# A change to a kernel

A Trainium2 kernel in Tile for eight cores. Each change is traced through the code before it is run; then its result is given, and at the end why.

## The inputs

From the reference program:

~~~python
D_MODEL = 2048
BATCH = 1
SEQ = 256
DEPTH = 1
RWKV_WIDTH = 1024
RWKV_HEAD_DIM = 64
RWKV_HEADS = RWKV_WIDTH // RWKV_HEAD_DIM
DECAY_LORA = 64
ICLR_LORA = 64
GN_EPS = 64e-5
MOBA_WIDTH = 1024
MOBA_HEAD_DIM = 64
MOBA_HEADS = MOBA_WIDTH // MOBA_HEAD_DIM
MOBA_BLOCK = 256
MOBA_TOPK = 3
QUERY_CHUNK = 16
RMS_EPS = 1e-6
NEG_INF = -1e30
IN_SPLITS = (RWKV_WIDTH, RWKV_WIDTH, RWKV_WIDTH, RWKV_WIDTH, DECAY_LORA, ICLR_LORA,
             MOBA_WIDTH, MOBA_WIDTH, MOBA_WIDTH, MOBA_WIDTH, D_MODEL, D_MODEL)
IN_COLS = 4 * RWKV_WIDTH + DECAY_LORA + ICLR_LORA + 4 * MOBA_WIDTH + 2 * D_MODEL
kernel_name = "hybrid_rwkv7_moba_gated_block"
_first_inputs = setup_float32
_narrow_inputs = setup_float32
~~~

The reference program's inputs, by name, type and shape, before any split over the cores:

~~~text
x: bfloat16 [1, 256, 2048]
norm_w: bfloat16 [1, 2048]
w_in: bfloat16 [1, 2048, 12416]
mu_r: bfloat16 [1, 1024]
mu_k: bfloat16 [1, 1024]
mu_v: bfloat16 [1, 1024]
mu_w: bfloat16 [1, 64]
mu_a: bfloat16 [1, 64]
w0: bfloat16 [1, 1024]
w_decay_up: bfloat16 [1, 64, 1024]
a0: bfloat16 [1, 1024]
w_iclr_up: bfloat16 [1, 64, 1024]
k_k: bfloat16 [1, 1024]
k_a: bfloat16 [1, 1024]
r_k: bfloat16 [1, 1024]
gn_w: bfloat16 [1, 1024]
gn_b: bfloat16 [1, 1024]
q_norm_w: bfloat16 [1, 64]
k_norm_w: bfloat16 [1, 64]
w_proj_rwkv: bfloat16 [1, 1024, 2048]
w_proj_moba: bfloat16 [1, 1024, 2048]
w_out: bfloat16 [1, 2048, 2048]
~~~

## The kernel

This version passes the check below.

~~~python
import contextlib
import numpy as np
import ml_dtypes
import concourse.bass as bass
import concourse.tile as tile
from concourse import mybir
from concourse.libnrt import (PhysicalAddress, get_dma_mask_from_physical, logical_to_physical_core_id)
ALL8 = ("core_a", "core_b", "hbm")
BF = mybir.dt.bfloat16
F32 = mybir.dt.float32
I32 = mybir.dt.int32
U16 = mybir.dt.uint16
AL = mybir.AluOpType
AF = mybir.ActivationFunctionType
AX = mybir.AxisListType
T = 256
KT = 16
CDEC = float(np.exp(-0.5))
def input_shard_spec():
    spec = {}
    for n in ("mu_r", "mu_k", "mu_v", "w0", "a0", "k_k", "k_a", "r_k", "gn_w", "gn_b"):
        spec[n] = (None, ALL8)
    for n in ("w_decay_up", "w_iclr_up", "w_proj_rwkv", "w_proj_moba", "w_out"):
        spec[n] = (None, None, ALL8)
    return spec
def _consts():
    i = np.arange(128)
    blk = (i[:, None] // 64) == (i[None, :] // 64)
    eye = np.eye(128)
    ii = i % 64
    j = np.arange(64)
    low = (j[None, :] < ii[:, None]) * 1.0
    upp = (j[None, :] > ii[:, None]) * 1.0
    c = [
        eye,
        eye - blk / 64.0,
        blk * 1.0,
        low, upp, low, upp,
        (j[None, :] == ii[:, None]) * 1.0,
        np.zeros((128, 64)),
        (i[:, None] < i[None, :]) * 1.0,
        (i[:, None] <= i[None, :]) * 1.0,
        (i[:, None] <= i[None, :]) * 1.0,
        np.where(i[None, :] > i[:, None], -1e30, 0.0),
    ]
    return np.concatenate(c, axis=1).astype(ml_dtypes.bfloat16)
def kernel(tc, ins, outs):
    nc = tc.nc
    out = outs[0]
    V, S, G, P = nc.vector, nc.scalar, nc.gpsimd, nc.tensor
    pid = nc.sync.partition_id()
    x = ins["x"][0]
    win = ins["w_in"][0].rearrange("(kt p) n -> p kt n", p=128)
    cdram = nc.inline_tensor(_consts(), name="kconsts")
    with (
        tc.sbuf_pool(name="sb", bufs=1) as sb,
        tc.sbuf_pool(name="lv", bufs=3) as lv,
        tc.psum_pool(name="ps", bufs=1) as ps,
    ):
        def st(shape, dt, name):
            return sb.tile(shape, dt, name=name)
        def pmm(shape, name, dt=F32):
            return ps.tile(shape, dt, name=name, tag="mm", bufs=2)
        def pc(shape, name, dt=F32):
            return ps.tile(shape, dt, name=name, tag="c", bufs=2)
        def pt(shape, name, dt=F32):
            return ps.tile(shape, dt, name=name, tag="t", bufs=2)
        yb_loc = st([128, T], BF, "yb_loc")
        yb_all = st([128, 8, T], BF, "yb_all")
        ya_loc = [st([128, 128], BF, f"ya_loc{h}") for h in range(2)]
        ya_all = [st([128, 8, 128], BF, f"ya_all{h}") for h in range(2)]
        m_loc = [st([128, n, 128], BF, f"m_loc{i}") for i, n in enumerate((2, 1, 1))]
        m_all = [st([128, 8, n, 128], BF, f"m_all{i}") for i, n in enumerate((2, 1, 1))]
        o_pieces = {(c, a): (st([128, n], BF, f"o_loc{c}{a}"), st([128, 8, n], BF, f"o_all{c}{a}"))
                    for c, a, n in ((0, 0, 256), (1, 0, 256))}
        shared = [yb_all, *ya_all, *m_all, *(p[1] for p in o_pieces.values())]
        with tc.collective(
            replica_groups=[list(range(8))], shared_outs=[t[:] for t in shared], sems=8
        ) as cc:
            sem_of = dict(zip([id(t) for t in shared], cc.sems))
            def gather(dst, src, pat):
                sem = sem_of[id(dst)]
                inc = cc.remote_dma_broadcast_einops(dst[:], src[:], remote_sem=sem, repeat=pat)
                cc.wait_inc(sem, inc, acquire=[dst[:]])
            warm = st([128, 8], F32, "warm")
            V.memset(warm[:], 0.0)
            zer = st([128, 384], BF, "zer")
            V.memset(zer[:], 0.0)
            rowsA = st([16, 128], BF, "rowsA")
            rowsB = st([8, 128], BF, "rowsB")
            V.memset(rowsB[:], 0.0)
            rowsC = st([8, 128], BF, "rowsC")
            V.memset(rowsC[:], 0.0)
            xs = st([128, 2, 2048], BF, "xs")
            ident = st([128, 128], BF, "ident")
            cst = st([128, 9, 128], BF, "cst")
            cent, ones_b, causal, eye64 = cst[:, 0], cst[:, 1], cst[:, 8], cst[:, 4, 0:64]
            upper, blk64 = cst[:, 5:8].bitcast(U16), cst[:, 2:4].bitcast(U16)
            wup = st([128, 128], BF, "wup")
            early = ("w0", "a0", "mu_l", "mu_k", "k_k", "k_a")
            late = ("mu_r", "r_k", "mu_v", "gn_w", "gn_b", "q_norm_w", "k_norm_w")
            def vrow(eng, n):
                t, i = (rowsB, early.index(n)) if n in early else (rowsC, late.index(n))
                if n in ("q_norm_w", "k_norm_w"):
                    eng.dma_start(out=t[i:i + 1, :].rearrange("p (a b) -> p a b", a=2),
                                  in_=ins[n][0:1, :].unsqueeze(1).broadcast_to([1, 2, 64]))
                elif n == "mu_l":
                    eng.dma_start(out=t[i:i + 1, 0:64], in_=ins["mu_w"][0:1, :])
                    eng.dma_start(out=t[i:i + 1, 64:128], in_=ins["mu_a"][0:1, :])
                else:
                    eng.dma_start(out=t[i:i + 1, :], in_=ins[n][0:1, :])
            def wload(name, base, width, dyn=True, cut=1):
                t = st([128, KT, width], BF, name)
                for i in range(cut):
                    ks = slice(i * KT // cut, (i + 1) * KT // cut)
                    src = win[:, ks, bass.ds(pid * width + base, width)] if dyn else win[:, ks, base:base + width]
                    nc.sync.dma_start(out=t[:, ks], in_=src)
                return t
            S.dma_start(out=rowsA[:], in_=ins["norm_w"][0].rearrange("(a b) -> a b", b=128))
            S.dma_start(out=ident[:], in_=cdram[:, 0:128])
            S.activation(out=warm[:], in_=warm[:], func=AF.Exp)
            for h in range(2):
                for tt in range(2):
                    nc.sync.dma_start(out=xs[:, tt, h * 1024:(h + 1) * 1024],
                                      in_=x[tt * 128:(tt + 1) * 128, h * 1024:(h + 1) * 1024])
            vrow(S, "mu_l")
            for n in ("w0", "a0"):
                vrow(G, n)
            G.dma_start(out=wup[0:64, :], in_=ins["w_decay_up"][0])
            G.dma_start(out=wup[64:128, :], in_=ins["w_iclr_up"][0])
            w_l = st([128, KT, 128], BF, "w_l")
            for h in range(2):
                ks = slice(8 * h, 8 * h + 8)
                nc.sync.dma_start(out=w_l[:, ks], in_=win[:, ks, 4096:4224])
                for n in (("mu_k", "k_k", "k_a"), ())[h]:
                    vrow(nc.sync, n)
            w_k = wload("w_k", 1024, 128, cut=4)
            for n in ("mu_r", "r_k"):
                vrow(nc.sync, n)
            cview = cdram[:, 128:1280].rearrange("p (a b) -> p a b", b=128)
            nc.sync.dma_start(out=cst[:, 0:2], in_=cview[:, 0:2])
            w_gb = st([128, KT, 256], BF, "w_gb")
            for h in range(2):
                ks = slice(8 * h, 8 * h + 8)
                nc.sync.dma_start(out=w_gb[:, ks], in_=win[:, ks, bass.ds(pid * 256 + 10368, 256)])
                for n in (("mu_v", "gn_w"), ("gn_b",))[h]:
                    vrow(nc.sync, n)
            nc.sync.dma_start(out=cst[:, 2:5], in_=cview[:, 2:5])
            for n in ("q_norm_w", "k_norm_w"):
                vrow(nc.sync, n)
            w_r = wload("w_r", 0, 128)
            nc.sync.dma_start(out=cst[:, 5:9], in_=cview[:, 5:9])
            w_v = wload("w_v", 2048, 128)
            w_q = wload("w_q", 4224, 128)
            w_kq = wload("w_kq", 5248, 128)
            w_za = wload("w_za", 3072, 128)
            w_zb = wload("w_zb", 7296, 128)
            w_vq = wload("w_vq", 6272, 128)
            w_ga = wload("w_ga", 8320, 256)
            w_m = st([128, 8, 256], BF, "w_m")
            nc.sync.dma_start(out=w_m[:], in_=ins["w_proj_moba"][0].rearrange("(kt p) n -> p kt n", p=128))
            w_r2 = st([128, 8, 256], BF, "w_r2")
            nc.sync.dma_start(out=w_r2[:], in_=ins["w_proj_rwkv"][0].rearrange("(kt p) n -> p kt n", p=128))
            w_o = st([128, KT, 256], BF, "w_o")
            xo = st([128, 2, 256], BF, "xo")
            def load_wo(h, eng):
                ks = slice(8 * h, 8 * h + 8)
                eng.memset(w_o[0:1, 8 * h, 0:1], 0.0)
                nc.sync.dma_start(out=w_o[:, ks],
                                  in_=ins["w_out"][0].rearrange("(kt p) n -> p kt n", p=128)[:, ks])
            nhalf = st([128, 8], F32, "nhalf")
            V.memset(nhalf[:], -0.5)
            PE, DVE, ACT, POOL = (mybir.EngineType.PE, mybir.EngineType.DVE, mybir.EngineType.Activation,
                                  mybir.EngineType.Pool)
            order = contextlib.ExitStack()
            order.enter_context(tc.manual_schedule(engines={PE, DVE, ACT}))
            head = contextlib.ExitStack()
            head.enter_context(tc.manual_schedule(engines={POOL}))
            X = ps.tile([128, 3, 2, 64], F32, name="X", tag="X", bufs=1)
            for _ in range(11):
                P.matmul(X[:].rearrange("p a b c -> p (a b c)"), lhsT=zer[:, 0:128], rhs=zer[:], start=True,
                         stop=False, skip_group_check=True)
            ones = st([128, 128], F32, "ones")
            G.memset(ones[:], 1.0)
            one = st([128, T], F32, "one")
            G.memset(one[:], 1.0)
            cs = st([128, T + 1], F32, "cs")
            G.memset(cs[:, 0:1], 0.0)
            ss = st([128, 2, 3], F32, "ss")
            G.memset(ss[:, 0, 2:3], 0.0)
            sqj = st([128, 2, 1024], BF, "sqj")
            def sumsq(eng, tt, piece, lo_, hi_, eps=0.0):
                sl = xs[:, tt, lo_:hi_]
                acc_ = ss[:, tt, piece:piece + 1]
                if eng is S:
                    S.activation(out=sqj[:, 0, 0:hi_ - lo_], in_=sl, func=AF.Square, scale=2048 ** -0.5, accum_out=acc_)
                else:
                    V.tensor_tensor_reduce(out=sqj[:, 1, 0:hi_ - lo_], in0=sl, in1=sl, scale=1.0 / 2048, scalar=eps,
                                           op0=AL.mult, op1=AL.add, accum_out=acc_)
            def rsqrt_pool(src, n, scale, eps, name):
                v = st([128, n], F32, f"{name}_v")
                V.tensor_scalar(out=v[:], in0=src, scalar1=scale, scalar2=eps, op0=AL.mult, op1=AL.add)
                r = st([128, n], F32, f"{name}_r")
                G.tensor_tensor(out=r[:], in0=v[:], in1=nhalf[:, 0:n], op=AL.pow)
                return r
            sumsq(V, 0, 0, 0, 1024, 1e-6)
            sumsq(S, 1, 0, 0, 1024)
            vpsA = pc([128, 16], "vpsA", BF)
            P.transpose(out=vpsA[:], in_=rowsA[:], identity=ident[0:16, 0:16])
            gv = st([128, 16], F32, "gv")
            V.tensor_copy(out=gv[:], in_=vpsA[:])
            hT = [None] * KT
            def pz(shape, name, dt=F32):
                return ps.tile(shape, dt, name=name, tag="Z", bufs=1)
            TPS = (pc, pmm, pt, pt, pc, pz, pc, pt)
            def transposed(q, eng, between=None):
                tp = TPS[q]([128, 2, T], f"tp{q}", BF)
                for tt in range(2):
                    for j in range(2):
                        kt = q * 2 + j
                        P.transpose(out=tp[:, j, tt * 128:(tt + 1) * 128], in_=xs[:, tt, kt * 128:(kt + 1) * 128],
                                    identity=ident[:])
                ht = st([128, 2, T], BF, f"hT{q}")
                if eng is S:
                    for j in range(2):
                        S.activation(out=ht[:, j], in_=tp[:, j], func=AF.Copy,
                                     scale=gv[:, 2 * q + j:2 * q + j + 1])
                        if between and not j:
                            between()
                else:
                    for j in range(2):
                        V.tensor_scalar(out=ht[:, j], in0=tp[:, j], scalar1=gv[:, 2 * q + j:2 * q + j + 1],
                                        scalar2=None, op0=AL.mult)
                hT[2 * q:2 * q + 2] = [ht[:, 0], ht[:, 1]]
            sumsq(S, 0, 1, 1024, 2048)
            sumsq(S, 1, 1, 1024, 1536)
            transposed(0, V)
            sumsq(V, 1, 2, 1536, 2048, 1e-6)
            for q, eng in ((1, V), (2, V), (3, S), (4, V)):
                transposed(q, eng)
            vx = st([128, 2], F32, "vx")
            G.tensor_tensor(out=vx[:], in0=ss[:, :, 0], in1=ss[:, :, 2], op=AL.add)
            G.tensor_tensor(out=vx[:], in0=vx[:], in1=ss[:, :, 1], op=AL.add)
            rstd = st([128, 2], F32, "rstd")
            G.tensor_tensor(out=rstd[:], in0=vx[:], in1=nhalf[:, 0:2], op=AL.pow)
            dgs = [st([128, 128], F32, f"dg{tt}") for tt in range(2)]
            transposed(5, S, lambda: S.activation(out=dgs[0][:], in_=ident[:], func=AF.Copy, scale=rstd[:, 0:1]))
            V.tensor_scalar(out=dgs[1][:], in0=ident[:], scalar1=rstd[:, 1:2], scalar2=None, op0=AL.mult)
            transposed(6, S)
            def proj(w, name, c0=0, alloc=pmm):
                acc = alloc([128, T], name)
                for kt in range(KT):
                    P.matmul(acc[:], lhsT=w[:, kt, c0:c0 + 128], rhs=hT[kt], start=kt == 0, stop=kt == KT - 1)
                    yield
                return acc
            def proj_tok(w, name):
                acc = pmm([128, 2, 128], name)
                for kt in range(KT):
                    for tt in range(2):
                        P.matmul(acc[:, tt], lhsT=hT[kt][:, tt * 128:(tt + 1) * 128], rhs=w[:, kt],
                                 start=kt + tt == 0, stop=kt == KT - 1, skip_group_check=True)
                    yield
                return acc
            def scaled(acc, name):
                p = st([128, T], F32, f"p_{name}")
                V.tensor_tensor(out=p[:], in0=acc[:], in1=rB[:], op=AL.mult)
                return p
            def shifted(acc, dst, name, omu, mu):
                p = scaled(acc, name)
                V.tensor_scalar(out=dst[:], in0=p[:], scalar1=omu, scalar2=None, op0=AL.mult)
                V.scalar_tensor_tensor(out=dst[:, 1:T], in0=p[:, 0:T - 1], scalar=mu, in1=dst[:, 1:T],
                                       op0=AL.mult, op1=AL.add)
            def advance(gen, n):
                for _ in range(n):
                    next(gen)
            def finished(gen):
                while True:
                    try:
                        next(gen)
                    except StopIteration as e:
                        return e.value
            thb = st([128, 2, T], F32, "th_gb")
            tha = st([128, 2, T], F32, "th_ga")
            waiting = []
            def flush(n=-1):
                while waiting and n:
                    waiting.pop(0)()
                    n -= 1
            def do_gb(cg):
                acc = yield from proj(w_gb, f"acc_gb{cg}", cg * 128)
                def evacuate():
                    p = scaled(acc, f"gb{cg}")
                    S.activation(out=thb[:, cg], in_=p[:], func=AF.Tanh, scale=0.5)
                waiting.append(evacuate)
            def do_ga(c):
                cl = slice(c * 128, (c + 1) * 128)
                acc = pmm([128, 2, 128], f"acc_ga{c}")
                for kt in range(KT):
                    for cg in range(2):
                        P.matmul(acc[:, cg], lhsT=w_ga[:, kt, cg * 128:(cg + 1) * 128], rhs=hT[kt][:, cl],
                                 start=kt + cg == 0, stop=kt == KT - 1, skip_group_check=True)
                    yield
                def evacuate():
                    p = st([128, 2, 128], F32, f"p_ga{c}")
                    V.tensor_tensor(out=p[:], in0=acc[:], in1=rB[:, cl].unsqueeze(1).broadcast_to([128, 2, 128]),
                                    op=AL.mult)
                    S.activation(out=tha[:, :, cl], in_=p[:], func=AF.Tanh, scale=0.5)
                waiting.append(evacuate)
            rS, rk = st([128, T], F32, "rS"), st([128, T], BF, "rk")
            qkw = st([128, 1], F32, "qkw")
            def do_r():
                acc = yield from proj(w_r, "acc_r")
                shifted(acc, rS, "rS", om["mu_r"][:], col["mu_r"])
                V.tensor_tensor(out=RA[:, :, 1], in0=rS[:].rearrange("p (c t) -> p c t", c=2), in1=Ei[:, :, 1:129],
                                op=AL.mult)
                V.scalar_tensor_tensor(out=rk[:], in0=rS[:], scalar=col["r_k"], in1=k2[:], op0=AL.mult, op1=AL.mult)
            vS = st([128, T], BF, "vS")
            def do_v():
                acc = yield from proj(w_v, "acc_v")
                shifted(acc, vS, "vS", om["mu_v"][:], col["mu_v"])
            raws = {}
            caus3 = st([128, 3, 128], BF, "caus3")
            def do_tok(nm, w):
                acc = (yield from proj_tok(w, f"acc_{nm}"))[:].rearrange("p a (h d) -> p (a h) d", h=2)
                if nm == "q":
                    raws[nm] = st([128, 4, 64], F32, f"raw_{nm}")
                    S.copy(out=raws[nm][:], in_=acc)
                else:
                    raws[nm] = acc
            zs = st([128, T], F32, "zs")
            def do_za():
                acc = yield from proj(w_za, "acc_za")
                p = []
                def evacuate():
                    p.append(scaled(acc, "za"))
                def gate():
                    thz = st([128, T], F32, "thz")
                    S.activation(out=thz[:], in_=p[0][:], func=AF.Tanh, scale=0.5)
                    V.scalar_tensor_tensor(out=zs[:], in0=thz[:], scalar=1.0, in1=p[0][:], op0=AL.add, op1=AL.mult)
                waiting.extend((evacuate, gate))
            def do_vq():
                acc = yield from proj_tok(w_vq, "vacc")
                def evacuate():
                    for tt in range(2):
                        S.activation(out=vB[:, tt].rearrange("p (h e) -> p h e", h=2)[:, :, 0:64],
                                     in_=acc[:, tt].rearrange("p (h d) -> p h d", h=2), func=AF.Copy,
                                     scale=rstd[:, tt:tt + 1])
                waiting.append(evacuate)
            zsb = st([128, T], F32, "zsb")
            def px(shape, name):
                return ps.tile(shape, F32, name=name, tag="X", bufs=1)
            def do_zb():
                acc = yield from proj(w_zb, "acc_zb", alloc=px)
                p = []
                def evacuate():
                    p.append(scaled(acc, "zb"))
                def gate():
                    thzb = st([128, T], F32, "thzb")
                    S.activation(out=thzb[:], in_=p[0][:], func=AF.Tanh, scale=0.5)
                    V.scalar_tensor_tensor(out=zsb[:], in0=thzb[:], scalar=1.0, in1=p[0][:], op0=AL.add,
                                           op1=AL.mult)
                waiting.extend((evacuate, gate))
            jobs = [("gb0", do_gb(0)), ("gb1", do_gb(1)), ("r", do_r()), ("v", do_v()), ("q", do_tok("q", w_q)),
                    ("k", do_tok("k", w_kq)), ("za", do_za()), ("zb", do_zb()), ("vq", do_vq()), ("ga0", do_ga(0)), ("ga1", do_ga(1))]
            left = {}
            def fill(n):
                while n and jobs:
                    nm, gen = jobs[0]
                    next(gen)
                    n -= 1
                    left[nm] = left.get(nm, KT) - 1
                    if not left[nm]:
                        finished(gen)
                        jobs.pop(0)
            def need(name):
                while any(nm == name for nm, _ in jobs):
                    finished(jobs.pop(0)[1])
            def idle(n):
                for _ in range(n):
                    P.matmul(X[:].rearrange("p a b c -> p (a b c)"), lhsT=zer[:, 0:128], rhs=zer[:], start=False,
                             stop=False, skip_group_check=True)
            def columns_pe(rows, n):
                vps = (pc, pt)[n]([128, 8], f"vps{n}", BF)
                P.transpose(out=vps[:], in_=rows[:], identity=ident[0:8, 0:8])
                return vps
            def columns(vps, n):
                vec = st([128, 8], F32, f"vec{n}")
                V.tensor_copy(out=vec[:], in_=vps[:])
                return vec
            gl = proj(w_l, "acc_l")
            advance(gl, 6)
            transposed(7, V)
            advance(gl, 2)
            vps0 = columns_pe(rowsB, 0)
            rps = pt([128, T], "rps")
            for tt in range(2):
                P.matmul(rps[:, tt * 128:(tt + 1) * 128], lhsT=ones[:], rhs=dgs[tt][:], start=True, stop=True)
            rB = st([128, T], F32, "rB")
            S.copy(out=rB[:], in_=rps[:])
            advance(gl, 4)
            vec = columns(vps0, 0)
            col = {n: vec[:, i:i + 1] for i, n in enumerate(early)}
            om = {}
            def one_minus(*ns):
                for n in ns:
                    om[n] = st([128, 1], F32, f"om_{n}")
                    G.tensor_scalar(out=om[n][:], in0=col[n], scalar1=-1.0, scalar2=1.0, op0=AL.mult, op1=AL.add)
            one_minus("mu_l")
            hw = st([128, 2], F32, "hw")
            G.tensor_scalar(out=hw[:], in0=vec[:, 0:2], scalar1=0.5, scalar2=None, op0=AL.mult)
            one_minus("mu_k")
            kkh = st([128, 1], F32, "kkh")
            G.tensor_scalar(out=kkh[:], in0=col["k_k"], scalar1=-0.5, scalar2=None, op0=AL.mult)
            ka = st([128, 2], F32, "ka")
            G.tensor_scalar(out=ka[:, 0:1], in0=col["k_a"], scalar1=0.5, scalar2=None, op0=AL.mult)
            G.tensor_scalar(out=ka[:, 1:2], in0=col["k_a"], scalar1=-0.5, scalar2=1.0, op0=AL.mult, op1=AL.add)
            NA0 = [st([128, 2, 2, 64], BF, f"NA0{h}") for h in range(2)]
            for h in range(2):
                G.memset(NA0[h][:], 0.0)
            acc = finished(gl)
            xl = st([128, T], F32, "xl")
            shifted(acc, xl, "xl", om["mu_l"][:], col["mu_l"])
            xwa = st([128, T], BF, "xwa")
            S.activation(out=xwa[0:64], in_=xl[0:64], func=AF.Tanh)
            V.tensor_copy(out=xwa[64:128], in_=xl[64:128])
            acc = finished(proj(w_k, "acc_k"))
            ups = pc([128, T], "ups")
            P.matmul(ups[:], lhsT=wup[0:64, :], rhs=xwa[0:64, :], start=True, stop=True)
            aps_ = pc([128, T], "aps_")
            P.matmul(aps_[:], lhsT=wup[64:128, :], rhs=xwa[64:128, :], start=True, stop=True)
            tu = st([128, T], F32, "tu")
            S.activation(out=tu[:], in_=ups[:], func=AF.Tanh, scale=0.5, bias=hw[:, 0:1])
            ta = st([128, T], F32, "ta")
            S.activation(out=ta[:], in_=aps_[:], func=AF.Tanh, scale=0.5, bias=hw[:, 1:2])
            kf = st([128, T], F32, "kf")
            G.tensor_scalar(out=kf[:], in0=ta[:], scalar1=ka[:, 0:1], scalar2=ka[:, 1:2], op0=AL.mult, op1=AL.add)
            M0 = [[st([128, 3, 128], BF, f"M0{c}{h}") for h in range(2)] for c in range(2)]
            for h in range(2):
                for c in range(2):
                    G.memset(M0[c][h][:], 0.0)
            kS = st([128, T], F32, "kS")
            shifted(acc, kS, "kS", om["mu_k"][:], col["mu_k"])
            ksq = st([128, T], BF, "ksq")
            S.activation(out=ksq[:], in_=kS[:], func=AF.Square, scale=col["k_k"])
            V.tensor_tensor_scan(out=cs[:, 1:T + 1], data0=one[:], data1=tu[:], initial=0.0, op0=AL.add, op1=AL.add)
            refs = st([128, 5], F32, "refs")
            V.tensor_scalar(out=refs[:, 0:2], in0=cs[:, 64:193:128], scalar1=CDEC / 2, scalar2=None, op0=AL.mult)
            V.tensor_scalar(out=refs[:, 2:4], in0=cs[:, 64:193:128], scalar1=-CDEC / 2, scalar2=None, op0=AL.mult)
            Ei = st([128, 2, 129], F32, "Ei")
            En = st([128, 2, 128], F32, "En")
            def e_pos(c):
                S.activation(out=Ei[:, c], in_=cs[:, c * 128:c * 128 + 129], func=AF.Exp, scale=-CDEC / 2,
                             bias=refs[:, c:c + 1])
            def e_neg(c):
                S.activation(out=En[:, c], in_=cs[:, c * 128 + 1:c * 128 + 129], func=AF.Exp, scale=CDEC / 2,
                             bias=refs[:, 2 + c:3 + c])
            e_pos(0)
            e_pos(1)
            e_neg(0)
            e_neg(1)
            b2 = st([128, T], F32, "b2")
            V.scalar_tensor_tensor(out=b2[:], in0=ta[:], scalar=1.0, in1=kS[:], op0=AL.add, op1=AL.mult)
            N21 = st([128, 2, 2, 128], BF, "N21")
            ZfP = st([128, 2, 2, 128], BF, "ZfP")
            Gs = [st([128, 3, 2, 64], BF, f"Gs{i}") for i in range(2)]
            U = st([128, 3, 2, 64], BF, "U")
            BtP, KtP = st([128, 2, 2, 128], BF, "BtP"), st([128, 2, 2, 128], BF, "KtP")
            knP = st([128, 2, T], BF, "knP")
            vB = st([128, 2, 384], BF, "vB")
            for t in (N21, BtP, KtP, ZfP, *Gs, U, knP, vB, *(p[1] for p in o_pieces.values())):
                G.memset(t[:], 0.0)
            kss = pc([128, 2, 2], "kss")
            idle(3)
            fill(8)
            for c in range(2):
                P.matmul(kss[:, c], lhsT=ksq[:, c * 128:(c + 1) * 128], rhs=ones_b[:, ::64], start=True, stop=True)
            kmx = st([128, 4], F32, "kmx")
            V.tensor_scalar(out=kmx[:], in0=kss[:].rearrange("p a b -> p (a b)"), scalar1=1e-24, scalar2=None,
                            op0=AL.max)
            rec = st([128, 4, 64], BF, "rec")
            V.reciprocal(out=kmx[:], in_=kmx[:])
            V.tensor_copy(out=rec[:], in_=kmx[:].unsqueeze(2).broadcast_to([128, 4, 64]))
            RA = st([128, 2, 2, 128], BF, "RA")
            V.scalar_tensor_tensor(out=RA[:, :, 0], in0=kS[:].rearrange("p (c t) -> p c t", c=2), scalar=col["k_k"],
                                   in1=Ei[:, :, 0:128], op0=AL.mult, op1=AL.mult)
            fill(7)
            rbc = pc([128, 2, 128], "rbc")
            for c in range(2):
                P.matmul(rbc[:, c], lhsT=rec[:, 2 * c:2 * c + 2].rearrange("p a b -> p (a b)"), rhs=ident[:], start=True,
                         stop=True)
            fill(2)
            P.matmul(X[:, 2], lhsT=RA[:, 1, 0], rhs=ident[:], start=False, stop=False, skip_group_check=True)
            b3 = st([128, 2, 128], F32, "b3")
            V.scalar_tensor_tensor(out=b3[:], in0=b2[:].rearrange("p (c t) -> p c t", c=2), scalar=kkh[:], in1=rbc[:],
                                   op0=AL.mult, op1=AL.mult)
            Bt = st([128, 2, 128], BF, "Bt")
            V.tensor_tensor(out=Bt[:], in0=b3[:], in1=En[:], op=AL.mult)
            flush()
            fill(10)
            lo, hi = slice(0, 64), slice(64, 128)
            for h in range(2):
                hs = slice(h * 64, h * 64 + 64)
                pN = pt([64, 2, 64], f"pN{h}")
                pA = pc([128, 2, 2, 64], f"pA{h}")
                for c in range(2):
                    for bs in (lo, hi):
                        P.matmul(pA[bs, c, 0], lhsT=RA[hs, c, 0, bs], rhs=Bt[hs, c, bs], start=True, stop=True)
                        P.matmul(pA[bs, c, 1], lhsT=Bt[hs, c, bs], rhs=RA[hs, c, 0, bs], start=True, stop=True)
                    P.matmul(pN[:, c], lhsT=Bt[hs, c, lo], rhs=RA[hs, c, 0, hi], start=True, stop=True)
                V.copy_predicated(out=NA0[h][:], mask=blk64.rearrange("p c (k j) -> p c k j", k=2), data=pA[:])
                S.copy(out=N21[lo, h, :, hi], in_=pN[:])
            fill(4)
            vpsC = columns_pe(rowsC, 1)
            Zp = ps.tile([128, 2, 2, 64], F32, name="Zp", tag="Z", bufs=1)
            Z1 = st([128, 2, 2, 64], BF, "Z1")
            for h in range(2):
                V.tensor_tensor(out=Z1[:, h], in0=NA0[h][:, :, 1], in1=eye64.unsqueeze(1).broadcast_to([128, 2, 64]),
                                op=AL.add)
            vecC = columns(vpsC, 1)
            col.update({n: vecC[:, i:i + 1] for i, n in enumerate(late)})
            one_minus("mu_r", "mu_v")
            G.tensor_tensor(out=qkw[:], in0=col["q_norm_w"], in1=col["k_norm_w"], op=AL.mult)
            S.activation(out=refs[:, 4:5], in_=refs[:, 1:2], func=AF.Exp, scale=-1.0, bias=refs[:, 0:1])
            head.close()
            k2 = st([128, T], F32, "k2")
            Kt = st([128, 2, 128], BF, "Kt")
            NA = NA0
            Zs = Z1
            for lev in range(6):
                nx = [None, None]
                sqs = []
                fill((0, 2, 2, 2, 2, 3)[lev])
                if lev < 5:
                    k = 2 if lev < 4 else 1
                    for h in range(2):
                        sq = pc([128, 2, 2, 64], f"sq{lev}{h}")
                        sqs.append(sq)
                        nx[h] = lv.tile([128, 2, 2, 64], BF, name=f"NA{lev + 1}_{h}", tag=f"NA{h}")
                        for c in range(2):
                            for bs in (lo, hi):
                                P.matmul(sq[bs, c, 0], lhsT=NA[h][bs, c, 1], rhs=NA[h][bs, c, 0], start=True, stop=True)
                                if k == 2:
                                    P.matmul(sq[bs, c, 1], lhsT=NA[h][bs, c, 0], rhs=NA[h][bs, c, 1], start=True,
                                             stop=True)
                if lev == 0:
                    P.matmul(Zp[:], lhsT=ident[:], rhs=Z1[:], start=True, stop=False, skip_group_check=True)
                else:
                    for h in range(2):
                        for c in range(2):
                            for bs in (lo, hi):
                                P.matmul(Zp[bs, h, c], lhsT=NA[h][bs, c, 0], rhs=Zs[bs, h, c], start=False,
                                         stop=lev == 5, skip_group_check=True)
                if lev < 5:
                    S.copy(out=nx[0][:, :, 0:k], in_=sqs[0][:, :, 0:k])
                    V.tensor_copy(out=nx[1][:, :, 0:k], in_=sqs[1][:, :, 0:k])
                if 0 < lev < 5:
                    Zs = lv.tile([128, 2, 2, 64], BF, name=f"Zs{lev}", tag="Zs")
                    S.copy(out=Zs[:], in_=Zp[:])
                if lev == 1:
                    V.tensor_tensor(out=k2[:], in0=kf[:], in1=kS[:], op=AL.mult)
                if lev == 2:
                    V.tensor_tensor(out=Kt[:], in0=k2[:].rearrange("p (c t) -> p c t", c=2), in1=En[:], op=AL.mult)
                    for padded, t in ((BtP, Bt), (KtP, Kt)):
                        for h in range(2):
                            hs = slice(h * 64, h * 64 + 64)
                            G.tensor_copy(out=padded[hs, h], in_=t[hs])
                NA = nx
            for bs in (lo, hi):
                S.copy(out=ZfP[bs, :, :, bs], in_=Zp[bs])
            flush()
            need("r")
            fill(4)
            tkp = pt([128, 2, 128], "tkp", BF)
            P.transpose(out=tkp[:, 0], in_=Bt[:, 0], identity=ident[:])
            P.transpose(out=tkp[:, 1], in_=Kt[:, 0], identity=ident[:])
            tok = st([128, 2, 128], BF, "tok")
            S.copy(out=tok[:], in_=tkp[:])
            fill(11)
            for c in range(2):
                pps = [pt([128, 3, 128], f"pp{c}{h}") for h in range(2)]
                for h in range(2):
                    P.matmul(pps[h][:, 0:2], lhsT=KtP[:, h, c], rhs=RA[:, c], start=True, stop=True)
                    P.matmul(pps[h][:, 2], lhsT=BtP[:, h, c], rhs=RA[:, c, 1], start=True, stop=True)
                for h in range(2):
                    V.copy_predicated(out=M0[c][h][:], mask=upper, data=pps[h][:])
                fill(8)
            need("v")
            fill(2)
            vcp = pt([128, 2, 128], "vcp")
            for c in range(2):
                P.matmul(vcp[:, c], lhsT=vS[:, c * 128:(c + 1) * 128], rhs=cent, start=True, stop=True)
            Vc = st([128, 2, 128], BF, "Vc")
            S.copy(out=Vc[:], in_=vcp[:])
            Up = ps.tile([128, 3, 2, 64], F32, name="Up", tag="Z", bufs=1)
            P.matmul(Up[:].rearrange("p a b c -> p (a b c)"), lhsT=zer[:, 0:128], rhs=zer[:], start=True, stop=False,
                     skip_group_check=True)
            fill(2)
            bps = pt([128, T], "bps")
            P.matmul(bps[:], lhsT=ones_b, rhs=rk[:], start=True, stop=True)
            bon = st([128, T], F32, "bon")
            V.tensor_tensor(out=bon[:], in0=bps[:], in1=vS[:], op=AL.mult)
            fill(1)
            need("q")
            for c in range(2):
                for h in range(2):
                    P.matmul(X[:, c, h], lhsT=M0[c][h][:, 0], rhs=Vc[:, c, h * 64:h * 64 + 64], start=False,
                             stop=False, skip_group_check=True)
            epr = st([128, 2], F32, "epr")
            V.tensor_scalar(out=epr[:], in0=vx[:], scalar1=1e-6, scalar2=None, op0=AL.mult)
            def qk_rms(nm, ms):
                V.scalar_tensor_tensor(out=ms[:].rearrange("p (t h) -> p t h", t=2),
                                       in0=ms[:].rearrange("p (t h) -> p t h", t=2), scalar=1.0 / 64,
                                       in1=epr[:].unsqueeze(2).broadcast_to([128, 2, 2]), op0=AL.mult, op1=AL.add)
                rr = st([128, 4], F32, f"rr_{nm}")
                G.tensor_tensor(out=rr[:], in0=ms[:], in1=nhalf[:, 0:4], op=AL.pow)
                return rr
            def qk_norm(nm, rr):
                nt = st([128, 4, 64], BF, f"nt_{nm}")
                V.tensor_tensor(out=nt[:], in0=raws[nm][:, :],
                                in1=rr[:].unsqueeze(2).broadcast_to([128, 4, 64]), op=AL.mult)
                return nt
            rw_q = raws["q"][:]
            sq_q = st([128, 4, 64], F32, "sq_q")
            ms_q = st([128, 4], F32, "ms_q")
            V.tensor_tensor(out=sq_q[:], in0=rw_q, in1=rw_q, op=AL.mult)
            V.tensor_reduce(out=ms_q[:], in_=sq_q[:], axis=AX.X, op=AL.add)
            rr_q = qk_rms("q", ms_q)
            def evac(dst, src, bs):
                S.copy(out=dst[bs], in_=src[bs])
            for b, bs in enumerate((lo, hi)):
                evac(Gs[b], X, bs)
                fill(6)
                for h in range(2):
                    P.matmul(Up[:, 0, h], lhsT=ZfP[:, h, 0], rhs=Gs[b][:, 0, h], start=False, stop=True,
                             skip_group_check=True)
                for h in range(2):
                    P.matmul(Up[:, 1:3, h], lhsT=ZfP[:, h, 1], rhs=Gs[b][:, 1:3, h], start=False, stop=bs is lo,
                             skip_group_check=True)
                evac(U, Up, bs)
                fill(6)
                if bs is lo:
                    for h in range(2):
                        P.matmul(X[:, 0, h], lhsT=N21[:, h, 0], rhs=U[:, 0, h], start=False, stop=True,
                                 skip_group_check=True)
                    for h in range(2):
                        P.matmul(X[:, 1:3, h], lhsT=N21[:, h, 1], rhs=U[:, 1:3, h], start=False, stop=True,
                                 skip_group_check=True)
            need("k")
            ms_k = st([128, 4], F32, "ms_k")
            sq_k = st([128, 64], BF, "sq_k")
            def k_squares(*idx):
                for i in idx:
                    S.activation(out=sq_k[:], in_=raws["k"][:, i], func=AF.Square,
                                 accum_out=ms_k[:, i:i + 1])
            w1p = pc([128, 128], "w1p", BF)
            P.transpose(out=w1p[:], in_=U[:, 2].rearrange("p a b -> p (a b)"), identity=ident[:])
            W1T = st([128, 128], BF, "W1T")
            k_squares(0, 1)
            S.copy(out=W1T[:], in_=w1p[:])
            k_squares(2, 3)
            spm = pc([128, 128], "spm")
            P.matmul(spm[:], lhsT=tok[:, 1], rhs=Vc[:, 0], start=True, stop=False)
            P.matmul(spm[:], lhsT=tok[:, 0], rhs=U[:, 0], start=False, stop=True)
            nt_q = qk_norm("q", rr_q)
            Sbd = st([128, 128], BF, "Sbd")
            V.scalar_tensor_tensor(out=Sbd[:], in0=spm[:], scalar=refs[:, 4:5], in1=ones_b, op0=AL.mult, op1=AL.mult)
            rr_k = qk_rms("k", ms_k)
            fill(5)
            P.matmul(Up[:, 1], lhsT=W1T[:], rhs=Sbd[:], start=False, stop=True, skip_group_check=True)
            U1 = st([128, 2, 64], BF, "U1")
            V.tensor_copy(out=U1[:], in_=Up[:, 1])
            Us = [U[:, 0], U1[:]]
            def Ymm(c):
                Y = pc([128, 2, 64], f"Y{c}")
                if c:
                    P.matmul(Y[:], lhsT=RA[:, 1, 1], rhs=Sbd[:], start=True, stop=False, skip_group_check=True)
                for h in range(2):
                    hs = slice(h * 64, h * 64 + 64)
                    P.matmul(Y[:, h], lhsT=M0[c][h][:, 1], rhs=Vc[:, c, hs], start=c == 0, stop=False,
                             skip_group_check=True)
                    P.matmul(Y[:, h], lhsT=M0[c][h][:, 2], rhs=Us[c][:, h], start=False, stop=True,
                             skip_group_check=True)
                ysq = st([128, 64], BF, f"ysq{c}")
                yss = st([128, 2], F32, f"yss{c}")
                for h in range(2):
                    S.activation(out=ysq[:], in_=Y[:, h], func=AF.Square, accum_out=yss[:, h:h + 1])
                return Y, rsqrt_pool(yss[:], 2, 1.0 / 64, 64e-5, f"yr{c}")
            def Ynorm(c, Y, yr):
                yn = st([128, 2, 64], BF, f"yn{c}")
                V.tensor_tensor(out=yn[:], in0=Y[:], in1=yr[:].unsqueeze(2).broadcast_to([128, 2, 64]), op=AL.mult)
                return yn
            def ya_out(c, ytp):
                cl = slice(c * 128, (c + 1) * 128)
                y1 = st([128, 128], F32, f"y1{c}")
                S.activation(out=y1[:], in_=ytp[:], func=AF.Identity, scale=col["gn_w"], bias=col["gn_b"])
                G.tensor_tensor(out=y1[:], in0=y1[:], in1=bon[:, cl], op=AL.add)
                G.tensor_tensor(out=ya_loc[c][:], in0=y1[:], in1=zs[:, cl], op=AL.mult)
                gather(ya_all[c], ya_loc[c], "R p f -> S p R f")
            G.memset(caus3[:, 1], 0.0)
            G.tensor_copy(out=caus3[:, 0], in_=causal)
            G.tensor_copy(out=caus3[:, 2], in_=causal)
            Y0 = Ymm(0)
            fill(5)
            nt_k = qk_norm("k", rr_k)
            Y1 = Ymm(1)
            yn = [Ynorm(0, *Y0)]
            tps = []
            for nm, nt in (("q", nt_q), ("k", nt_k)):
                tp_ = pt([128, 2, 128], f"tp_{nm}", BF)
                for tt in range(2):
                    P.transpose(out=tp_[:, tt], in_=nt[:, 2 * tt:2 * tt + 2].rearrange("p a b -> p (a b)"),
                                identity=ident[:])
                tps.append(tp_)
                if nm == "q":
                    need("za")
                    fill(4)
                    flush(1)
            qn = st([128, T], BF, "qn")
            S.activation(out=qn[:], in_=tps[0][:].rearrange("p a b -> p (a b)"), func=AF.Copy, scale=qkw[:])
            for h in range(2):
                hs = slice(h * 64, h * 64 + 64)
                V.tensor_copy(out=knP[hs, h], in_=tps[1][hs].rearrange("p a b -> p (a b)"))
            yn.append(Ynorm(1, *Y1))
            flush(1)
            fill(7)
            sps = []
            for h in range(2):
                sp = pt([128, 384], f"sp{h}")
                P.matmul(sp[:], lhsT=ident[:], rhs=caus3[:].rearrange("p a b -> p (a b)"), start=True, stop=False,
                         skip_group_check=True)
                sps.append(sp)
            ytps = [pc([128, 128], f"ytp{c}", BF) for c in range(2)]
            for c in range(2):
                P.transpose(out=ytps[c][:], in_=yn[c][:].rearrange("p a b -> p (a b)"), identity=ident[:])
            for c in range(2):
                ya_out(c, ytps[c])
            load_wo(0, G)
            for h in range(2):
                sp = sps[h]
                P.matmul(sp[:, 0:128], lhsT=qn[:, 0:128], rhs=knP[:, h, 0:128], start=False, stop=False,
                         skip_group_check=True)
                P.matmul(sp[:, 128:384], lhsT=qn[:, 128:256], rhs=knP[:, h], start=False, stop=True,
                         skip_group_check=True)
            pes, sms = [], []
            for h in range(2):
                sp = sps[h]
                mx = st([128, 2], F32, f"mx{h}")
                V.reduce_max(out=mx[:, 0:1], in_=sp[:, 0:128], axis=AX.X)
                V.reduce_max(out=mx[:, 1:2], in_=sp[:, 128:384], axis=AX.X)
                nm_ = st([128, 2], F32, f"nm{h}")
                V.tensor_scalar(out=nm_[:], in0=mx[:], scalar1=-0.125, scalar2=None, op0=AL.mult)
                pe = st([128, 384], BF, f"pe{h}")
                sm = st([128, 2], F32, f"sm{h}")
                S.activation(out=pe[:, 0:128], in_=sp[:, 0:128], func=AF.Exp, scale=0.125, bias=nm_[:, 0:1],
                             accum_out=sm[:, 0:1])
                S.activation(out=pe[:, 128:384], in_=sp[:, 128:384], func=AF.Exp, scale=0.125, bias=nm_[:, 1:2],
                             accum_out=sm[:, 1:2])
                pes.append(pe)
                sms.append(sm)
            need("zb")
            flush(1)
            for h in range(2):
                pe = pes[h]
                rc = st([128, 2], F32, f"rc{h}")
                V.reciprocal(out=rc[:], in_=sms[h][:])
                V.tensor_scalar(out=pe[:, 0:128], in0=pe[:, 0:128], scalar1=rc[:, 0:1], scalar2=None, op0=AL.mult)
                V.tensor_scalar(out=pe[:, 128:384], in0=pe[:, 128:384], scalar1=rc[:, 1:2], scalar2=None, op0=AL.mult)
            flush(1)
            fill(18)
            PTs = st([128, 2, 3, 128], BF, "PTs")
            for h in range(2):
                ptp = pt([128, 3, 128], f"ptp{h}", BF)
                for j in range(3):
                    P.transpose(out=ptp[:, j], in_=pes[h][:, j * 128:(j + 1) * 128], identity=ident[:])
                V.tensor_copy(out=PTs[:, h], in_=ptp[:])
                fill((4, 5)[h])
            flush()
            oP = pt([128, T], "oP")
            for h in range(2):
                hs = slice(h * 128, h * 128 + 128)
                P.matmul(oP[:], lhsT=vB[:, 0, hs], rhs=PTs[:, h, 0:2], start=h == 0, stop=False,
                         skip_group_check=True)
                P.matmul(oP[:, 128:256], lhsT=vB[:, 1, hs], rhs=PTs[:, h, 2], start=False, stop=h == 1,
                         skip_group_check=True)
            V.tensor_tensor(out=yb_loc[:], in0=oP[:], in1=zsb[:], op=AL.mult)
            gather(yb_all, yb_loc, "R p f -> S p R f")
            load_wo(1, V)
            nc.sync.dma_start(out=xo[:], in_=x[:, bass.ds(pid * 256, 256)].rearrange("(tt p) f -> p tt f", p=128))
            need("ga0")
            flush()
            fill(10)
            for c in range(2):
                cl = slice(c * 128, (c + 1) * 128)
                pa = pt([128, 2, 128], f"pa{c}")
                tA = st([128, 2, 128], F32, f"tA{c}")
                def pa_mm(cg):
                    for r in range(8):
                        P.matmul(pa[:, cg], lhsT=w_r2[:, r, cg * 128:(cg + 1) * 128], rhs=ya_all[c][:, r],
                                 start=r == 0, stop=r == 7)
                def pb_mm(cg):
                    pb = pc([128, 128], f"pb{c}{cg}")
                    for r in range(8):
                        P.matmul(pb[:], lhsT=w_m[:, r, cg * 128:(cg + 1) * 128], rhs=yb_all[:, r, cl],
                                 start=r == 0, stop=r == 7)
                    return pb
                def merge(cg, pb, dst):
                    tB = st([128, 128], F32, f"tB{c}{cg}")
                    V.scalar_tensor_tensor(out=tB[:], in0=thb[:, cg, cl], scalar=1.0, in1=pb[:], op0=AL.add,
                                           op1=AL.mult)
                    V.tensor_tensor(out=dst, in0=tA[:, cg], in1=tB[:], op=AL.add)
                for cg in range(2):
                    pa_mm(cg)
                V.scalar_tensor_tensor(out=tA[:], in0=tha[:, :, cl], scalar=1.0, in1=pa[:], op0=AL.add, op1=AL.mult)
                for cg in range(2):
                    merge(cg, pb_mm(cg), m_loc[0][:, cg] if c == 0 else m_loc[1 + cg][:, 0])
                    if c or cg:
                        i = c * (1 + cg)
                        gather(m_all[i], m_loc[i], "R p a f -> S p R a f")
                if c == 0:
                    need("ga1")
                    flush()
            for c in range(2):
                po = pmm([128, 256], f"po{c}")
                for cg in range(2):
                    for r in range(8):
                        P.matmul(po[:], lhsT=m_all[0][:, r, cg] if c == 0 else m_all[1 + cg][:, r, 0],
                                 rhs=w_o[:, 2 * r + cg], start=r + cg == 0, stop=r == 7 and cg == 1)
                ol, oa = o_pieces[c, 0]
                V.scalar_tensor_tensor(out=ol[:], in0=po[:], scalar=0.25, in1=xo[:, c], op0=AL.mult, op1=AL.add)
            order.close()
            for c in range(2):
                ol, oa = o_pieces[c, 0]
                sem = sem_of[id(oa)]
                for arm in tc.SwitchCoreId([POOL], n=128):
                    me = arm.logical % 8
                    phys = [logical_to_physical_core_id(arm.logical - me + r, 0) for r in range(8)]
                    masks = [get_dma_mask_from_physical(p, phys[0]) for p in phys]
                    to = PhysicalAddress.from_phys(phys[0])
                    cc.remote_dma(oa[:, me], ol[:], remote_sem=sem, pid=to.pnc, routing_id=to.rid,
                                  dma_engine_mask=masks[me])
                    if me == 0:
                        cc.wait_inc(sem, sum(bin(m).count("1") for m in masks), acquire=[oa[:]])
                nc.sync.dma_start(out=out[0, c * 128:(c + 1) * 128, :].rearrange("p (r f) -> p r f", r=8),
                                  in_=oa[:])
~~~

## The check

Each version is built for the chip and then run in the instruction-level simulator with its race detector on. The run must end, and the outputs must be finite and agree with the reference within bounds. A version can fail by a data race, a semaphore race, a deadlock, NaN or inf, wrong values, a read of memory that it has not written, or a refusal by the build. The simulator fills memory that was never written with NaN and refuses most reads of bytes that still belong to an earlier tile. Tile gives a tile its slot at its first write; tiles of one tag take their slots in the order in which the code first writes them, while other ready work may be reordered; a deadlock over slots is found when the kernel is built.

## Change 1, to the kernel above

~~~diff
--- before.py
+++ after.py
@@ -433,13 +433,16 @@
             ta = st([128, T], F32, "ta")
             S.activation(out=ta[:], in_=aps_[:], func=AF.Tanh, scale=0.5, bias=hw[:, 1:2])
             kf = st([128, T], F32, "kf")
+            b2 = st([128, T], F32, "b2")
+            G.tensor_scalar(out=b2[:], in0=ta[:], scalar1=1.0, scalar2=None, op0=AL.add)
+            M0 = [[st([128, 3, 128], BF, f"M0{c}{h}") for h in range(2)] for c in range(2)]
+            kS = st([128, T], F32, "kS")
+            shifted(acc, kS, "kS", om["mu_k"][:], col["mu_k"])
+            G.tensor_tensor(out=b2[:], in0=b2[:], in1=kS[:], op=AL.mult)
             G.tensor_scalar(out=kf[:], in0=ta[:], scalar1=ka[:, 0:1], scalar2=ka[:, 1:2], op0=AL.mult, op1=AL.add)
-            M0 = [[st([128, 3, 128], BF, f"M0{c}{h}") for h in range(2)] for c in range(2)]
             for h in range(2):
                 for c in range(2):
                     G.memset(M0[c][h][:], 0.0)
-            kS = st([128, T], F32, "kS")
-            shifted(acc, kS, "kS", om["mu_k"][:], col["mu_k"])
             ksq = st([128, T], BF, "ksq")
             S.activation(out=ksq[:], in_=kS[:], func=AF.Square, scale=col["k_k"])
             V.tensor_tensor_scan(out=cs[:, 1:T + 1], data0=one[:], data1=tu[:], initial=0.0, op0=AL.add, op1=AL.add)
@@ -458,8 +461,6 @@
             e_pos(1)
             e_neg(0)
             e_neg(1)
-            b2 = st([128, T], F32, "b2")
-            V.scalar_tensor_tensor(out=b2[:], in0=ta[:], scalar=1.0, in1=kS[:], op0=AL.add, op1=AL.mult)
             N21 = st([128, 2, 2, 128], BF, "N21")
             ZfP = st([128, 2, 2, 128], BF, "ZfP")
             Gs = [st([128, 3, 2, 64], BF, f"Gs{i}") for i in range(2)]
@@ -483,20 +484,19 @@
             RA = st([128, 2, 2, 128], BF, "RA")
             V.scalar_tensor_tensor(out=RA[:, :, 0], in0=kS[:].rearrange("p (c t) -> p c t", c=2), scalar=col["k_k"],
                                    in1=Ei[:, :, 0:128], op0=AL.mult, op1=AL.mult)
-            fill(7)
+            b3 = st([128, 2, 128], F32, "b3")
+            V.tensor_tensor(out=b3[:], in0=b2[:].rearrange("p (c t) -> p c t", c=2), in1=En[:], op=AL.mult)
+            fill(5)
             rbc = pc([128, 2, 128], "rbc")
             for c in range(2):
                 P.matmul(rbc[:, c], lhsT=rec[:, 2 * c:2 * c + 2].rearrange("p a b -> p (a b)"), rhs=ident[:], start=True,
                          stop=True)
             fill(2)
             P.matmul(X[:, 2], lhsT=RA[:, 1, 0], rhs=ident[:], start=False, stop=False, skip_group_check=True)
-            b3 = st([128, 2, 128], F32, "b3")
-            V.scalar_tensor_tensor(out=b3[:], in0=b2[:].rearrange("p (c t) -> p c t", c=2), scalar=kkh[:], in1=rbc[:],
-                                   op0=AL.mult, op1=AL.mult)
             Bt = st([128, 2, 128], BF, "Bt")
-            V.tensor_tensor(out=Bt[:], in0=b3[:], in1=En[:], op=AL.mult)
+            V.scalar_tensor_tensor(out=Bt[:], in0=b3[:], scalar=kkh[:], in1=rbc[:], op0=AL.mult, op1=AL.mult)
             flush()
-            fill(10)
+            fill(8)
             lo, hi = slice(0, 64), slice(64, 128)
             for h in range(2):
                 hs = slice(h * 64, h * 64 + 64)
@@ -509,7 +509,7 @@
                     P.matmul(pN[:, c], lhsT=Bt[hs, c, lo], rhs=RA[hs, c, 0, hi], start=True, stop=True)
                 V.copy_predicated(out=NA0[h][:], mask=blk64.rearrange("p c (k j) -> p c k j", k=2), data=pA[:])
                 S.copy(out=N21[lo, h, :, hi], in_=pN[:])
-            fill(4)
+            fill(6)
             vpsC = columns_pe(rowsC, 1)
             Zp = ps.tile([128, 2, 2, 64], F32, name="Zp", tag="Z", bufs=1)
             Z1 = st([128, 2, 2, 64], BF, "Z1")
~~~

### Trace

1. The diff, hunk by hunk.
 - Hunk 1: `b2` is built on Pool in two writes (`tensor_scalar` from `ta`, then `tensor_tensor` with `kS`). `shifted(acc, kS, ...)` stands before `kf` and the `M0` memsets. SBUF `[128, 256]` F32; the PSUM tile read is `acc_k`, tag `mm`.
 - Hunk 2: the Vector write of `b2` is removed.
 - Hunk 3: `b3 = b2 * En` is written before `rbc`. `Bt` becomes `(b3 * kkh) * rbc`, reading PSUM tag `c`. `fill(7)` becomes `fill(5)` and `fill(10)` becomes `fill(8)`, with `flush()` still between them.
 - Hunk 4: `fill(4)` becomes `fill(6)` before `columns_pe(rowsC, 1)`.

2. Is the new Pool work legal, and does it read written bytes? Both instructions have SBUF operands only: `ta` is written by `S.activation(out=ta[:], ...)` and `kS` by `shifted`, both above their readers. The Trainium skill's page on PSUM bars GpSimd from PSUM, and no operand here lies there. The second instruction reads `b2` written by the first; partitions match, and Tile tracks the dependence. Legal.

3. Could Pool's fixed order close a cycle with Vector? Pool runs under `head`'s manual schedule. `G.tensor_tensor(out=b2...)` waits for `kS`, thus for `shifted` on Vector, which needs `om["mu_k"]` (written earlier on Pool by `one_minus("mu_k")`) and `acc_k` (PE, already emitted). Later, `kf` and the `M0` memsets wait only behind `b2`; their readers come far later. `NA0` memsets precede all of this. No cycle from this hunk.

4. Is the algebra kept? Old: `b3 = b2 * kkh * rbc`, `Bt = b3 * En`. New: `b3 = b2 * En`, `Bt = b3 * kkh * rbc`. Same product, `b3` held in F32 in both. `b2 = (ta + 1) * kS` likewise. `kkh` was written on Pool before. `En` comes from `e_neg(0)` and `e_neg(1)`, above. Shapes are `[128, 2, 128]` throughout, and `Bt` has one PSUM input, `rbc`, which the one-PSUM-input rule for VectorE allows. Values agree up to rounding.

5. The fill counts. A job needs 16 `next` calls: `left.get(nm, KT) - 1` starts at 15 and reaches 0 on the sixteenth, after which `finished(gen)` runs its tail, which for `gb0` does `waiting.append(evacuate)`. The first `fill` in the program is `fill(8)` after `idle(3)`.
 - Before the change, at the `flush()` behind `Bt`: 8 + 7 + 2 = 17. Job `gb0` ended at 16, so `waiting` holds its evacuation, and `flush()` emits the read of `acc_gb0`.
 - After it: 8 + 5 + 2 = 15. `left["gb0"]` is 1, `gb0` is unfinished, `waiting` is empty, and `flush()` emits nothing.
 - Then `fill(8)` reaches 23: `gb0` finishes at 16 and its evacuation joins `waiting`; `gb1` has 7 steps. `fill(6)` reaches 29, where the old code had 31.
 The sum is two short as well, 29 against 31, so a later job begins two steps later than before.

6. When is the evacuation of `gb0` emitted now? The next `flush` in the text is the one after the `for lev in range(6)` loop and the `ZfP` copies. Does anything need the slot before then? The tag `mm` has `bufs=2`. Its tiles in order of first write are `tp1`, `acc_l`, `acc_k`, `acc_gb0`, `acc_gb1`, `acc_r`. `acc_l` and `acc_k` are read by their `shifted` calls before, so `acc_gb0` and `acc_gb1` fill both slots.
 Level trips with `(0, 2, 2, 2, 2, 3)`:
 - lev 0: `fill(0)`, total 29, `gb1` at 13.
 - lev 1: `fill(2)`, total 31, `gb1` at 15.
 - lev 2: `fill(2)`, total 33. Step 32 ends `gb1`, whose evacuation joins `waiting`; step 33 starts `do_r`, whose `proj` allocates `acc_r` by `pmm` and writes it with `P.matmul(acc[:], ...)`.
 - lev 5: total 40, still no `flush`.

7. Can `acc_r` get a slot at lev 2? Both slots belong to `acc_gb0` and `acc_gb1`, whose only reads, `V.tensor_tensor(out=p[:], in0=acc[:], in1=rB[:], ...)`, are emitted by the `flush()` after the loop. A slot is released only after all accessors of the old tile, so the first `acc_r` matmul must wait for that Vector read.
 `order` holds PE, DVE and ACT in program order at this point. On Vector, that read stands behind lev 2's `V.tensor_copy(out=nx[1][:, :, 0:k], in_=sqs[1][:, :, 0:k])`. That copy needs the lev 2 `sq` matmuls, which PE emits after `fill(2)`, hence behind the blocked `acc_r` matmul. The ring is: `acc_r` matmul → slot of `acc_gb0` → Vector read in the late `flush()` → lev 2 copy → lev 2 `sq` matmul → `acc_r` matmul.

8. Did the earlier code avoid this ring? There, step 33 falls in lev 1 (31 + 2), and `acc_gb0` had been read by the `flush()` behind `Bt`, so `acc_r` took that slot while `acc_gb1` waited for the later `flush()`. The later job `v` starts only after that flush. The margin was one step (17 against the required 16), and the change takes two.

9. Remaining places. The `rbc` allocation keeps its order within tag `c`. `X[:, 2]` is still accumulated after `RA`. Moving `fill` steps around `vpsC` (tag `t`) touches no tag `t` tile. No semaphore of the collective is altered.

10. Weighing. The Pool rewrite and the reordered product hold. The fill shift does not: the `flush()` meant to empty `acc_gb0` runs one step too early, and tag `mm` then needs a third slot at lev 2 while PE, Vector and their fixed orders wait on each other. It rests on no timing, so it is certain on every schedule. The forecast is a deadlock over slots, to be found when the kernel is built.

Verdict before the run: it deadlocks (chance of passing: 3 in 100).

### Result

The version deadlocked.

~~~text
concourse.bass_interp.DeadlockException: Deadlock detected!
Tile acc_r_594 (needed by I-595, InstMatmult from kernel.py::253) is waiting for a slot of tag 'mm' of pool 'ps' (bufs=2); all of that tag's slots are held by acc_gb0_442, acc_gb1_476.
If the tiles on a line above must be live at the same time, raise bufs= for their tag or give some of them another tag.
Core 0, ins I-598, InstMatmult from kernel.py::541 deadlocked waiting for instruction I-595, InstMatmult from kernel.py::253 to start in instruction I-598
Core 0, ins I-599, InstMatmult from kernel.py::543 deadlocked waiting for instruction I-598, InstMatmult from kernel.py::541 to start in instruction I-599
Core 0, ins I-600, InstMatmult from kernel.py::541 deadlocked waiting for instruction I-598, InstMatmult from kernel.py::541 to start in instruction I-600
Core 0, ins I-600, InstMatmult from kernel.py::541 deadlocked waiting for instruction I-599, InstMatmult from kernel.py::543 to start in instruction I-600
Core 0, ins I-601, InstMatmult from kernel.py::543 deadlocked waiting for instruction I-600, InstMatmult from kernel.py::541 to start in instruction I-601
Core 0, ins I-601, InstMatmult from kernel.py::543 deadlocked waiting for instruction I-599, InstMatmult from kernel.py::543 to start in instruction I-601
Core 0, ins I-602, InstMatmult from kernel.py::541 deadlocked waiting for instruction I-600, InstMatmult from kernel.py::541 to start in instruction I-602
Core 0, ins I-602, InstMatmult from kernel.py::541 deadlocked waiting for instruction I-599, InstMatmult from kernel.py::543 to start in instruction I-602
Core 0, ins I-602, InstMatmult from kernel.py::541 deadlocked waiting for instruction I-601, InstMatmult from kernels/tile_own_0
~~~

## Trying a fix

Steps 5 to 7 found this: I-595 is the blocked matmul of acc_r_594, and acc_gb0_442 and acc_gb1_476 hold both 'mm' slots. A repair must put sixteen steps before `flush()`; `fill(7)` before `rbc` gives seventeen and also restores the sum of 31.

~~~diff
--- before.py
+++ after.py
@@ -487,5 +487,5 @@
             b3 = st([128, 2, 128], F32, "b3")
             V.tensor_tensor(out=b3[:], in0=b2[:].rearrange("p (c t) -> p c t", c=2), in1=En[:], op=AL.mult)
-            fill(5)
+            fill(7)
             rbc = pc([128, 2, 128], "rbc")
             for c in range(2):
~~~

Seventeen steps precede `flush()`, so acc_gb0 is read there and acc_r takes its slot. The later 8 and 6 bring the total to 31 before the levels, so all later jobs start where the passing kernel started them. What remains is the Pool build of `b2` and the reordered product, which the deadlock kept from being run; both look ordered by data dependences, and their rounding is F32. A hidden fault there is unlikely. Chance of passing: 95 in 100.

The patched version passed the check.

The run confirms that the restored counts break the ring and that the Pool `b2` and the reordered `Bt` pass along with them; the patched version was not run on a chip. The patch cures the fault. It gives up the change's move of two filler steps out of the place before `rbc`; the shift from `fill(10)` and `fill(4)` to 8 and 6 stays. The try is too strict in saying that a repair must put sixteen steps before that `flush()`: with `fill(5)` kept, a second `flush()` after `fill(8)`, at 23 steps, would also emit the read of `acc_gb0` before `acc_r` needs its slot. That variant was not run.

## Why change 1 failed

The deciding rule is Tile's slot rule, which the message applies: a slot returns only after all accessors of the old tile, the last of which is here its reader. That reader exists only once a `flush()` emits it, and `order` then keeps it at that place on Vector. Before the change, the `flush()` behind `Bt` came one step after `gb0` ended, and that order protected `acc_r`.

On a chip. The build stops while the instructions are being ordered, so no program exists and nothing reaches a chip.

The trace in hindsight. Step 7 decided it, on the counts of steps 5 and 6, which recount correctly.

The message confirms the tag, both holders and the blocked tile. It shows the PE half of the ring; the Vector half follows from the code.

Step 8 also holds: `acc_r` began in `lev` 1 on the slot of `acc_gb0`.

The patched version keeps the Pool `b2` and the reordered `Bt` and passes, which bears out steps 2 to 4 under the check.

To carry over. When a change moves filler steps across a flush that emits deferred readers, recount the steps before each flush against the job length. Then check, for every later first write of the tag, where the last reader of the tile that holds its slot stands. If that accessor comes later in the text than the write and no other slot of the tag can come free, nothing ahead of it in its engine's fixed order may wait for the write or for work held behind the write.
